# A change to a kernel

A Trainium2 kernel in raw Bass for eight cores. Each change is traced through the code before it is run; then its result is given, and at the end why.

## The inputs

From the reference program:

~~~python
D_MODEL = 1024
BATCH = 8
SEQ = 2048
DEPTH = 1
DEC_BATCH = 128
DEC_SEQ = 8
PAST_LEN = 16384
PAGE_SIZE = 128
RET_HEADS = 4
RET_DK = D_MODEL // RET_HEADS
RET_DV = D_MODEL // RET_HEADS
RET_WIDTH = RET_HEADS * RET_DV
RET_CHUNK = 128
ROPE_BASE = 10000.0
CONV_DIM = D_MODEL
CONV_WIDTH = 3
MEM_LEN = 256
MEM_HEADS = 4
MEM_HEAD_DIM = D_MODEL // MEM_HEADS
MEM_WIDTH = MEM_HEADS * MEM_HEAD_DIM
N_BRANCH = 3
EPS = 1e-6
IN_SIZES = (RET_HEADS * RET_DK, RET_HEADS * RET_DK, RET_WIDTH, RET_WIDTH,
            CONV_DIM, CONV_DIM, CONV_DIM, CONV_DIM,
            MEM_WIDTH, MEM_WIDTH, N_BRANCH * D_MODEL)
IN_TOTAL = sum(IN_SIZES)
kernel_name = 'hybrid_retention_shortconv_memxattn_step'
def setup_inputs(seed: int = 0) -> dict:
    key = jax.random.key(seed)
    ks = jax.random.split(key, 24)
    f32 = jnp.float32
    nrm = lambda k, s, sc: jax.random.normal(k, s, f32) * sc
    return {
        'x_prompt': nrm(ks[0], (BATCH, SEQ, D_MODEL), 1.0),
        'x_sample': nrm(ks[1], (DEC_BATCH, DEC_SEQ, D_MODEL), 1.0),
        'state_ret': nrm(ks[2], (DEPTH, DEC_BATCH, RET_HEADS, RET_DK, RET_DV), 0.5),
        'state_conv': nrm(ks[3], (DEPTH, DEC_BATCH, CONV_WIDTH - 1, CONV_DIM), 1.0),
        'cache_mem_k': nrm(ks[4], (DEPTH, DEC_BATCH, MEM_LEN, MEM_HEADS, MEM_HEAD_DIM), 1.0),
        'cache_mem_v': nrm(ks[5], (DEPTH, DEC_BATCH, MEM_LEN, MEM_HEADS, MEM_HEAD_DIM), 1.0),
        'mem_prompt': nrm(ks[6], (BATCH, MEM_LEN, D_MODEL), 1.0),
        'norm_g': 1.0 + nrm(ks[7], (DEPTH, D_MODEL), 0.02),
        'w_in': nrm(ks[8], (DEPTH, D_MODEL, IN_TOTAL), D_MODEL ** -0.5),
        'b_gate': nrm(ks[9], (DEPTH, N_BRANCH * D_MODEL), 0.02),
        'ret_norm_g': 1.0 + nrm(ks[10], (DEPTH, RET_HEADS, RET_DV), 0.02),
        'conv_w': nrm(ks[11], (DEPTH, CONV_WIDTH, CONV_DIM), CONV_WIDTH ** -0.5),
        'conv_b': nrm(ks[12], (DEPTH, CONV_DIM), 0.02),
        'w_ret_o': nrm(ks[13], (DEPTH, RET_WIDTH, D_MODEL), RET_WIDTH ** -0.5),
        'w_conv_o': nrm(ks[14], (DEPTH, CONV_DIM, D_MODEL), CONV_DIM ** -0.5),
        'w_mem_o': nrm(ks[15], (DEPTH, MEM_WIDTH, D_MODEL), MEM_WIDTH ** -0.5),
        'w_out': nrm(ks[16], (DEPTH, D_MODEL, D_MODEL), D_MODEL ** -0.5),
        'mem_norm_g': 1.0 + nrm(ks[17], (DEPTH, D_MODEL), 0.02),
        'w_mem_kv': nrm(ks[18], (DEPTH, D_MODEL, 2 * MEM_WIDTH), D_MODEL ** -0.5),
        'final_norm_g': 1.0 + nrm(ks[19], (D_MODEL,), 0.02),
    }
~~~

## The kernel

This version passes the check below. Parts that the changes do not touch are left out, as marked.

~~~python
import contextlib
import numpy as np
import concourse.bass as bass
import concourse.mybir as mybir
from concourse.bass_utils import run_bass_kernel_spmd
F32 = mybir.dt.float32
BF16 = mybir.dt.bfloat16
AF = mybir.ActivationFunctionType
ALU = mybir.AluOpType
AX = mybir.AxisListType
NCORES = 8
D = 1024
LP = 2048
NB = 16
LS = 8
NS = NB * LS
NT = LP + NS
NTILE = NT // 128
PAST = 16384
EPS = 1e-6
# ... lines 21 to 23 left out
class Tally:
# ... lines 25 to 35 left out
    def up(self, *key):
        return self._count(1, key)
    def dma(self, *key):
        return self._count(16, key)
    def at(self, *key):
        return self.sem, self.numbers[key] if self.final else self.numbers.get(key, 1)
    def end(self):
        return self.sem, max(self.numbers.values(), default=1)
def _consts():
# ... lines 45 to 56 left out
    epsC = EPS * np.exp(-2.0 * lg64[None, :] * (j[:, None] + 1.0))
# ... lines 58 to 111 left out
def _program(numbers, final):
# ... lines 113 to 130 left out
    yp = dout("yp", [LP, D]); ys = dout("ys", [NS, D])
# ... lines 132 to 134 left out
    with contextlib.ExitStack() as es:
        def sb(name, shape, dt=F32):
            return es.enter_context(nc.sbuf_tensor(name, list(shape), dt))
        def tally(name, beside=None):
            sem = None if beside else es.enter_context(nc.semaphore(name))
            return Tally(sem, numbers.setdefault(name, {}), final, beside)
# ... lines 141 to 148 left out
        epsb = sb("epsb", [128, 2])
        svec = sb("svec", [128, 64]); hbg = sb("hbg", [128, 24])
        ssb = sb("ssb", [128, 64])
# ... lines 152 to 156 left out
        def F(off, n, parts=128):
            return work[0:parts, off:off + n]
        def H(off, n, parts=128):
            return work[0:parts, off:off + n // 2].bitcast(BF16)
        c_in = tally("c_in"); svec_mm = tally("svec_mm"); gx_mm = tally("gx_mm"); dve_const = tally("dve_const"); pool_const = tally("pool_const")
        g_in = tally("g_in")
        w_in = [tally("w_in%d" % i) for i in range(NSLOT)]
        x_in = [tally("x_in%d" % i) for i in range(6)]
        x_sq = tally("x_sq"); x_var = tally("x_var"); x_rstd = tally("x_rstd", x_var); x_norm = tally("x_norm")
        x_tr = tally("x_tr"); x_lo = tally("x_lo"); x_hi = tally("x_hi")
        sc_in = tally("sc_in"); sc_mm = tally("sc_mm"); sc_out = tally("sc_out")
        cv_mm = tally("cv_mm"); cu_out = tally("cu_out"); pre_out = tally("pre_out"); cv_out = tally("cv_out")
        halo = tally("halo"); tap1 = tally("tap1"); tap2 = tally("tap2", tap1); silu_out = tally("silu_out")
        cb_out = tally("cb_out"); ob_cv = tally("ob_cv"); tail_mm = tally("tail_mm"); tail_out = tally("tail_out")
        tail_in = tally("tail_in"); o_nc = tally("o_nc")
        m_in = [tally("m_in%d" % i) for i in range(2)]; m_sq = tally("m_sq", x_sq); m_var = tally("m_var", x_var); m_rstd = tally("m_rstd", x_var)
        m_norm = tally("m_norm", x_norm); m_tr = tally("m_tr"); m_out = tally("m_out", x_norm)
        kv_mm = tally("kv_mm"); kv_sb = tally("kv_sb"); kv_stg = tally("kv_stg")
        o_kv = [tally("o_kv%d" % i) for i in range(2)]
        y_mm = tally("y_mm"); gl_mm = tally("gl_mm"); gl_out = tally("gl_out"); y_out = tally("y_out"); merged = tally("merged")
        ring_in = [tally("ring_in%d" % i) for i in range(4)]
        mz = tally("mz")
        mq_mm = tally("mq_mm"); mq_out = tally("mq_out"); mg_mm = tally("mg_mm"); mg_th = tally("mg_th"); mg_out = tally("mg_out")
        sq_mm = tally("sq_mm"); sq_out = tally("sq_out"); sg_mm = tally("sg_mm"); sg_th = tally("sg_th")
        sc_sum = tally("sc_sum"); s_max = tally("s_max"); sgs_out = tally("sgs_out", s_max); s_exp = tally("s_exp"); s_rec = tally("s_rec", s_max); s_p = tally("s_p", s_max)
        sp_tr = tally("sp_tr"); sp_out = tally("sp_out", s_max); so_out = tally("so_out", s_max); sf_tr = tally("sf_tr"); sf_out = tally("sf_out")
        at_mm = tally("at_mm"); at_max = tally("at_max"); at_exp = tally("at_exp"); at_rec = tally("at_rec", at_max); at_p = tally("at_p", at_max)
        pt_tr = tally("pt_tr"); pt_out = tally("pt_out"); av_mm = tally("av_mm"); av_out = tally("av_out")
        hc_in = tally("hc_in"); mask_in = tally("mask_in"); masks_in = tally("masks_in")
        cs_in = [tally("cs_in%d" % i) for i in range(2)]
        ss_in = [tally("ss_in%d" % i) for i in range(6)]; o_nrs = [tally("o_nrs%d" % i) for i in range(6)]
        r_mm = tally("r_mm"); r_prod = tally("r_prod"); r_rot = tally("r_rot");
        vg_mm = tally("vg_mm"); v_out = tally("v_out"); rg_silu = tally("rg_silu")
        kt_tr = tally("kt_tr"); kt_out = tally("kt_out"); rs_mm = tally("rs_mm"); rs_out = tally("rs_out")
        o_mm = tally("o_mm"); st_mm = tally("st_mm"); st_out = tally("st_out"); st_bf = tally("st_bf"); o_nrp = tally("o_nrp")
        o_sq = tally("o_sq"); o_var = tally("o_var"); o_rstd = tally("o_rstd", o_var); o_norm = tally("o_norm")
        ot_tr = tally("ot_tr"); ot_out = tally("ot_out")
        sr_mm = tally("sr_mm"); sr_prod = tally("sr_prod"); sr_rot = tally("sr_rot"); sv_mm = tally("sv_mm"); sg_out = tally("sg_out", rg_silu)
        rss_mm = tally("rss_mm"); rss_out = tally("rss_out"); qs_out = tally("qs_out", rss_out); kts_tr = tally("kts_tr"); kts_out = tally("kts_out")
        kd_out = tally("kd_out"); ss_bf = tally("ss_bf"); sx_mm = tally("sx_mm"); sk_mm = tally("sk_mm"); ss_new = tally("ss_new")
# ... lines 197 to 203 stand in the diff
        hb = [early[:, 12288 + i * 1024:12288 + (i + 1) * 1024] for i in range(4)]
        t_cu = [F(i * 512, 512) for i in range(2)]
        t_cv = [F(1024 + i * 512, 512) for i in range(3)]
        t_th = [F(2560 + i * 512, 512) for i in range(3)]
        pre = [F(4096 + i * 516, 514) for i in range(4)]
        preS = [F(6160 + i * 160, 160).rearrange("p (b r) -> p b r", r=10) for i in range(2)]
        scT = F(6480, 256).rearrange("p (c r) -> p c r", c=8)
        tl = F(6736, 272).rearrange("p (c r) -> p c r", c=8)
        memx = [F(7008 + i * 1024, 1024) for i in range(2)]
        memb = [H(9056 + i * 512, 1024) for i in range(2)]
        sctm = F(10080, 1024, 32)
        svt = F(11104, 128, 64)
        xjunk = H(11360, 1024)
        grow = F(12000, 1024, 1); onef = F(13024, 128, 1)
        tst = F(12000, 1024, 34)
        memT = H(13024, 2048).rearrange("p (k m) -> p k m", k=8)
        KT = H(14048, 2048).rearrange("p (k m) -> p k m", k=8)
        Vp = H(15072, 2048).rearrange("p (t d) -> p t d", t=2)
        stg = [F(4096 + i * 512, 512) for i in range(2)]
        t_gl = [F(i * 512, 512) for i in range(4)]
        t_gl2 = [F(11776 + i * 512, 512) for i in range(4)]
        t_y2 = [gaux[:, i * 512:(i + 1) * 512] for i in range(2)]
        mq = [H(i * 512, 1024) for i in range(2)]
        mp = [H(1024 + i * 512, 1024) for i in range(2)]
        mpt = [H(2048 + i * 512, 1024) for i in range(2)]
        mg = [F(3072 + i * 512, 512) for i in range(4)]
        qms = H(5120, 1024); pms = H(10752, 1024)
        kvf = [H(6144 + i * 1024, 2048) for i in range(4)]
        kvr = [v.rearrange("p (j c m) -> p j c m", j=4, c=2) for v in kvf]
        gs = [F(10240, 256), F(11296, 256)]; Ps = H(10496, 256); osb = H(10624, 256)
        nmx = [F(11264 + i * 8, 4) for i in range(2)]
        rdx = [F(11268 + i * 8, 4) for i in range(2)]
        nm_s = F(11280, 1); rd_s = F(11281, 1)
        tmp = [F(i * 512, 512) for i in range(4)]
        rq = [H(2048, 1024), H(3072, 1024)]; rk = H(2560, 1024)
        vtm = H(3584, 1024).rearrange("p (c e) -> p c e", c=4)
        kdt = H(4096, 1024).rearrange("p (x e) -> p x e", x=8)
        onb = H(4608, 1024).rearrange("p (c e) -> p c e", c=4)
        stm = H(5120, 512)
        gate = [F(5376 + i * 256, 256) for i in range(5)]
# ... lines 244 to 259 left out
        fx = [F(2048 + i * 1024, 1024) for i in range(6)]
        fsq = [H(8192, 1024), H(11008, 1024)]
        wo = [H(11776 + i * 2048, 4096).rearrange("p (k n) -> p k n", k=8) for i in range(2)]
        gfin = F(15872, 1024)
# ... lines 264 to 696 left out
        def pe_last(pe):
# ... lines 698 to 726 left out
            for t in range(10, NTILE):
                pe_final(pe, t)
        def pe_final(pe, t):
# ... lines 730 to 736 left out
            for j in range(2):
                if t >= 2:
                    pe.wait_ge(*f_add.at(t - 2, j))
                mm8(pe, bank[4 + 2 * (t % 2) + j][:], lambda k: mgd[:, k, t * 128:(t + 1) * 128], lambda k: wo[j][:, k, :]).then_inc(*f_mm.up(t, j))
        def wait_wo(pe, j):
            pe.wait_ge(*wo_in.at(1))
        def scalar(act):
# ... lines 744 to 749 left out
            for i, (c, g) in enumerate(items):
# ... lines 751 to 755 left out
                if g == 1 and 2 <= c < 4:
                    t = c - 2
                    act.wait_ge(*m_in[t].at(t))
                    act.activation(out=memb[t], in_=memx[t], func=AF.Square, scale=1.0 / 32, accum_out=ssb[:, 16 + t:17 + t]).then_inc(*m_sq.up(t))
# ... lines 760 to 769 left out
                act.activation(out=v3(t_cv[i % 3][:, 0:n]), in_=cur, func=AF.Identity, bias=cbias[:, c:c + 1], scale=cw[:, 2, c:c + 1]).then_inc(*cv_out.up(i))
# ... lines 771 to 780 left out
        def act_xsq(act, t):
            act.wait_ge(*x_in[t % 6].at(t))
            if t > 0:
                act.wait_ge(*x_sq.at(t - 1))
            if t >= 6:
                act.wait_ge(*x_var.at(t - 6))
            act.activation(out=xjunk, in_=xbuf[t % 6], func=AF.Square, scale=1.0 / 32, accum_out=ssb[:, t % 6:t % 6 + 1]).then_inc(*x_sq.up(t))
        def act_xstat(act, i):
            for t in (2 * i + 6, 2 * i + 7):
                if t < NTILE:
# ... lines 791 to 808 left out
        def act_pgroup(act, b, q):
# ... lines 810 to 815 left out
            act.activation(out=t[:, 0:n], in_=pbank(b, q, 1)[:, 0:n], func=AF.Tanh, bias=hbg[:, col:col + 1], scale=0.5).then_inc(*gl_out.up(b, q))
        def act_mq(act, i):
            for d in range(2):
# ... lines 819 to 821 left out
                act.activation(out=mq[i % 2][:, d * 512:d * 512 + 512], in_=bank[mnum['q', (i, d)] % 2][:], func=AF.Copy, scale=1.0 / 16).then_inc(*mq_out.up(i, d))
        def act_mg(act, i, e):
# ... lines 824 to 828 left out
            act.activation(out=mg[(i % 2) * 2 + e], in_=bank[mnum['g', (i, e)] % 2][:], func=AF.Tanh, scale=0.5).then_inc(*mg_th.up(i, e))
        def act_msq(act, h):
# ... lines 831 to 834 left out
            for d in range(2):
                ins = act.activation(out=diag(qms, d), in_=four(bank[mnum['sq', (h,)] % 2][:, d * 128:d * 128 + 128]), func=AF.Copy, scale=1.0 / 16)
# ... lines 837 to 840 left out
            act.activation(out=gs[h % 2], in_=bank[mnum['sg', (h,)] % 2][:, 0:256], func=AF.Tanh, scale=0.5).then_inc(*sg_th.up(h))
        def act_mem(act):
# ... lines 843 to 847 left out
            for i in range(16):
# ... lines 849 to 851 left out
                for c in range(4):
# ... lines 853 to 856 left out
                    act.activation(out=mp[i % 2][:, c * 256:(c + 1) * 256], in_=bank[2 + c // 2][:, (c % 2) * 256:(c % 2) * 256 + 256], func=AF.Exp,
                                   bias=nmx[i % 2][:, c:c + 1], scale=1.0, accum_out=rdx[i % 2][:, c:c + 1]).then_inc(*at_exp.up(i, c))
                if i < 15:
                    act_mq(act, i + 1)
                    act_mg(act, i + 1, 0)
                    if g == 2:
                        act.wait_ge(*s_max.at(h))
                        act.activation(out=Ps, in_=bank[7][:, 0:256], func=AF.Exp, bias=nm_s, scale=1.0, accum_out=rd_s).then_inc(*s_exp.up(h))
# ... lines 865 to 887 left out
        def act_squares(act, s):
            for c in range(4):
# ... lines 890 to 892 left out
                act.activation(out=scr[c % 2], in_=bank[4 + c // 2][:, (c % 2) * 256:(c % 2) * 256 + 256], func=AF.Square, scale=1.0 / 16,
                               accum_out=o_stat[s % 2][:, c:c + 1]).then_inc(*o_sq.up(s, c))
        def act_vg(act, s, c):
# ... lines 896 to 899 left out
            act.activation(out=vtm[:, c, :], in_=bank[c][:, 0:256], func=AF.Copy, scale=kdecC[:, s // 4:s // 4 + 1]).then_inc(*v_out.up(s, c))
# ... lines 901 to 906 left out
        def act_ot(act, s):
            h, g = s // 4, s % 4
            act.wait_ge(*ot_tr.at(s))
            for e in range(2):
                act.activation(out=ob[:, h * 2 + e, sl(g)], in_=bankh[7][:, e * 512:(e + 1) * 512], func=AF.Copy, scale=gretT[:, h * 2 + e:h * 2 + e + 1]).then_inc(*ot_out.up(s, e))
        def act_ssq(act, h):
# ... lines 913 to 917 left out
            for e in range(2):
                act.activation(out=sxq[:, e * 128:(e + 1) * 128], in_=bank[6][:, e * 128:(e + 1) * 128], func=AF.Square, scale=1.0 / 16).then_inc(*sx_sq.up(h, e))
        def act_sroot(act, h):
# ... lines 921 to 923 left out
            act.activation(out=srs, in_=bank[6][:, 256:384], func=AF.Sqrt, bias=epsb[:, 0:1], scale=1.0).then_inc(*sx_root.up(h))
# ... lines 925 to 950 left out
                    act_squares(act, s - 1)
                    act_sample(act, 4 * s - 3)
                act_vg(act, s, 0)
                if s > 0:
                    act_sample(act, 4 * s - 2)
                act_vg(act, s, 1)
                if s > 0:
                    act_sample(act, 4 * s - 1)
                act_vg(act, s, 2)
                act_kt(act, s)
                act_vg(act, s, 3)
                if g == 0:
                    act_svg(act, h)
                if s > 0:
                    act_ot(act, s - 1)
        def act_last(act):
            act_state(act, 15, 0)
            act_state(act, 15, 1)
            act_sample(act, 60)
            for g in range(5):
                n = width(g)
                for c in range(8):
                    q = g * 8 + c
                    act.wait_ge(*gl_mm.at(0, q))
                    if q >= 4:
                        act.wait_ge(*y_out.at(0, q - 4))
                    elif q == 0:
                        act.wait_ge(*r_rot.at(15, 1, 1))
                    act.activation(out=u_gl[q % 4][:, 0:n], in_=bank[2 * (q % 2) + 1][:, 0:n], func=AF.Tanh, bias=hbg[:, c:c + 1], scale=0.5).then_inc(*gl_out.up(0, q))
                    if g == 0:
                        if c == 0:
                            act_state(act, 15, 2)
                        if c < 3:
                            act_sample(act, 61 + c)
                        if c == 2:
                            act_squares(act, 15)
                        if c == 6:
                            act_ot(act, 15)
                            act_ssq(act, 3)
                        if c == 7:
# ... lines 991 to 998 stand in the diff
                act.wait_ge(*f_sq.at(t - 2))
            elif t == 0:
                act.wait_ge(*rs_out.at(15))
                act.wait_ge(*o_mm.at(15, 1))
            act.activation(out=fsq[t % 2], in_=fx[t % 6], func=AF.Square, scale=1.0 / 32, accum_out=ssb[:, 24 + t % 6:25 + t % 6]).then_inc(*f_sq.up(t))
        def vector(dve):
            dve.wait_ge(*c_in.at('ident'))
            dve.tensor_copy(out=idb[:], in_=idf[:]).then_inc(*dve_const.up('idb'))
            dve.wait_ge(*svec_mm.at())
            dve.tensor_copy(out=svec[:], in_=bank[0][:, 0:64]).then_inc(*dve_const.up('svec0'))
            dve.wait_ge(*dve_const.at('svec0'))
            dve.tensor_scalar(out=hbg[:], in0=bg, scalar1=0.5, scalar2=None, op0=ALU.mult).then_inc(*dve_const.up('svec'))
            dve.wait_ge(*gx_mm.at())
            for j in range(2):
                ins = dve.tensor_copy(out=gaux[:, j * 512:(j + 1) * 512], in_=bank[1 + j][:])
            ins.then_inc(*dve_const.up('gain'))
            dve.wait_ge(*dve_const.at('gain'))
            dve_xnorm(dve, 0)
            dve_xnorm(dve, 1)
            dve_xnorm(dve, 2)
            dve_xhi(dve, 1)
            dve_xnorm(dve, 3)
            dve_xhi(dve, 3)
            for i, (c, g) in enumerate(items):
                n = width(g)
                def v3(a):
                    return a if g < 4 else a.rearrange("p (b t) -> p b t", t=8)
                if g < 4:
                    p = pre[i % 4]
                    cur, m1, m2 = p[:, 2:514], p[:, 1:513], p[:, 0:512]
                else:
                    p = preS[c % 2]
                    cur, m1, m2 = p[:, :, 2:10], p[:, :, 1:9], p[:, :, 0:8]
                q = 4 * i
                tc = t_cv[i % 3][:, 0:n]
                if 0 < i < 7:
                    dve_xnorm(dve, 2 * i + 4)
                if 0 < i < 6:
                    dve_xnorm(dve, 2 * i + 5)
                dve.wait_ge(*cv_mm.at(i, 1))
# ... lines 1039 to 1047 left out
                dve.tensor_tensor(out=cur, in0=v3(bank[(q + 1) % 6][:, 0:n]), in1=v3(t_cu[i % 2][:, 0:n]), op=ALU.mult).then_inc(*pre_out.up(i))
# ... lines 1049 to 1054 left out
                if g == 2 and 2 <= c < 4:
# ... lines 1056 to 1058 left out
                    dve.scalar_tensor_tensor(out=memb[t], in0=memx[t], scalar=ssb[:, 16 + t:17 + t], in1=gaux[:], op0=ALU.mult, op1=ALU.mult).then_inc(*m_norm.up(t))
                dve.wait_ge(*cv_out.at(i))
                dve.wait_ge(*halo.at(i))
                dve.scalar_tensor_tensor(out=v3(tc), in0=m1, scalar=cw[:, 1, c:c + 1], in1=v3(tc), op0=ALU.mult, op1=ALU.add).then_inc(*tap1.up(i))
# ... lines 1063 to 1069 left out
                dve.scalar_tensor_tensor(out=v3(tc), in0=m2, scalar=cw[:, 0, c:c + 1], in1=v3(tc), op0=ALU.mult, op1=ALU.add).then_inc(*tap2.up(i))
                dve.wait_ge(*tap2.at(i))
                dve.wait_ge(*cv_mm.at(i, 2))
                dve.tensor_tensor(out=tc, in0=bank[(q + 2) % 6][:, 0:n], in1=tc, op=ALU.mult).then_inc(*cb_out.up(i))
# ... lines 1074 to 1078 left out
        def dve_xnorm(dve, t):
# ... lines 1080 to 1082 left out
            dve.scalar_tensor_tensor(out=hb[t % 4], in0=xbuf[t % 6], scalar=ssb[:, t % 6:t % 6 + 1], in1=gaux[:], op0=ALU.mult, op1=ALU.mult).then_inc(*x_norm.up(t))
# ... lines 1084 to 1102 left out
        def dve_pgroup(dve, b, q):
# ... lines 1104 to 1108 left out
            if b == 1:
                dve.scalar_tensor_tensor(out=mgd[:, c, sl(g)], in0=t_gl[q % 4][:, 0:n], scalar=1.0, in1=y, op0=ALU.add, op1=ALU.mult).then_inc(*y_out.up(b, q))
            else:
                if q >= 2:
                    dve.wait_ge(*merged.at(b, q - 2))
                dve.scalar_tensor_tensor(out=t_y2[q % 2][:, 0:n], in0=t_gl2[q % 4][:, 0:n], scalar=1.0, in1=y, op0=ALU.add, op1=ALU.mult).then_inc(*y_out.up(b, q))
        def dve_mg(dve, i, e):
            t = mg[(i % 2) * 2 + e]
            dve.wait_ge(*mg_th.at(i, e))
            dve.scalar_tensor_tensor(out=t, in0=t, scalar=1.0, in1=bank[mnum['g', (i, e)] % 2][:], op0=ALU.add, op1=ALU.mult).then_inc(*mg_out.up(i, e))
        def dve_msg(dve, h):
            dve.wait_ge(*sg_th.at(h))
            dve.scalar_tensor_tensor(out=gs[h % 2], in0=gs[h % 2], scalar=1.0, in1=bank[mnum['sg', (h,)] % 2][:, 0:256], op0=ALU.add, op1=ALU.mult).then_inc(*sgs_out.up(h))
        def dve_mem(dve):
# ... lines 1123 to 1125 left out
            for i in range(16):
# ... lines 1127 to 1135 left out
                dve.reciprocal(out=rdx[i % 2], in_=rdx[i % 2]).then_inc(*at_rec.up(i))
                dve.wait_ge(*at_rec.at(i))
                for c in range(4):
                    dve.tensor_scalar(out=P[:, c * 256:(c + 1) * 256], in0=P[:, c * 256:(c + 1) * 256], scalar1=rdx[i % 2][:, c:c + 1], scalar2=0.5,
                                      op0=ALU.mult, op1=ALU.mult).then_inc(*at_p.up(i, c))
# ... lines 1141 to 1153 left out
                if g == 2:
                    dve.wait_ge(*s_exp.at(h))
                    dve.reciprocal(out=rd_s, in_=rd_s).then_inc(*s_rec.up(h))
                    dve.wait_ge(*s_rec.at(h))
                    dve.tensor_scalar(out=Ps, in0=Ps, scalar1=rd_s, scalar2=0.5, op0=ALU.mult, op1=ALU.mult).then_inc(*s_p.up(h))
                if g == 3:
# ... lines 1160 to 1163 left out
                    dve.tensor_tensor(out=osb, in0=bank[7][:, 0:256], in1=gs[h % 2], op=ALU.mult).then_inc(*so_out.up(h))
                for e in range(2):
# ... lines 1166 to 1169 left out
                    dve.tensor_tensor(out=ob[:, h * 2 + e, sl(g)], in0=bank[4 + e][:], in1=mg[(i % 2) * 2 + e], op=ALU.mult).then_inc(*av_out.up(i, e))
# ... lines 1171 to 1181 left out
        def dve_state(dve, s, c):
# ... lines 1183 to 1192 left out
            else:
                dve.wait_ge(*(st_out.at(s, c - 1) if c > 0 else st_out.at(s - 1, 3)))
                dve.scalar_tensor_tensor(out=S32[c % 2], in0=S32[1 - c % 2], scalar=CDC[h], in1=bank[4 + c % 2][:], op0=ALU.mult, op1=ALU.add).then_inc(*st_out.up(s, c))
        def dve_rot(dve, s, x):
# ... lines 1197 to 1205 left out
            dve.tensor_tensor(out=tmp[0], in0=p1, in1=cs, op=ALU.mult).then_inc(*r_prod.up(s, x, 0))
            dve.tensor_tensor(out=tmp[1], in0=p2, in1=sn, op=ALU.mult).then_inc(*r_prod.up(s, x, 1))
            dve.tensor_tensor(out=tmp[2], in0=p1, in1=sn, op=ALU.mult).then_inc(*r_prod.up(s, x, 2))
            dve.tensor_tensor(out=tmp[3], in0=p2, in1=cs, op=ALU.mult).then_inc(*r_prod.up(s, x, 3))
        def dve_srot(dve, h):
# ... lines 1211 to 1216 left out
            for i, (d, tab) in enumerate(((0, cs), (1, sn), (0, sn), (1, cs))):
                dve.tensor_tensor(out=tmp[i][:, 0:256].rearrange("p (x t) -> p x t", x=2), in0=b4[:, :, d, :], in1=tab, op=ALU.mult).then_inc(*sr_prod.up(h, i))
        def dve_sscore(dve, h):
# ... lines 1220 to 1224 left out
            dve.tensor_tensor(out=stmS, in0=bank[6][:, 384:512], in1=maskSf, op=ALU.mult).then_inc(*rss_out.up(h))
            for d in range(2):
                ins = dve.tensor_tensor(out=rqdS[:, d * 128:(d + 1) * 128].rearrange("p (b t) -> p b t", t=8), in0=rS[:, d, 0, :].rearrange("p (b t) -> p b t", t=8),
                                        in1=qdecS[:, h, :].unsqueeze(1).to_broadcast([128, NB, 8]), op=ALU.mult)
            ins.then_inc(*qs_out.up(h))
        def dve_snorm(dve, h):
            dve.wait_ge(*sx_root.at(h))
            dve.reciprocal(out=srs, in_=srs).then_inc(*sx_rstd.up(h))
# ... lines 1233 to 1235 left out
            for e in range(2):
                dve.scalar_tensor_tensor(out=snorm[:, e * 128:(e + 1) * 128], in0=bank[6][:, e * 128:(e + 1) * 128], scalar=gretT[:, h * 2 + e:h * 2 + e + 1],
                                         in1=srs, op0=ALU.mult, op1=ALU.mult).then_inc(*sx_norm.up(h, e))
        def dve_norm(dve, s):
# ... lines 1240 to 1242 left out
            for c in range(4):
                ins = dve.scalar_tensor_tensor(out=onb[:, c, :], in0=bank[4 + c // 2][:, (c % 2) * 256:(c % 2) * 256 + 256], scalar=o_rs[s % 2][:, c:c + 1],
                                               in1=gate[(4 * s + c) % 5], op0=ALU.mult, op1=ALU.mult)
            ins.then_inc(*o_norm.up(s))
        def dve_sample(dve, n):
            dve.wait_ge(*sk_mm.at(n))
            dve.scalar_tensor_tensor(out=Ss32[n % 6], in0=Ss32[n % 6], scalar=CDS[n // 16], in1=bank[7][:], op0=ALU.mult, op1=ALU.add).then_inc(*ss_new.up(n))
        def dve_ret(dve):
            for s in range(16):
# ... lines 1252 to 1258 left out
                        dve_snorm(dve, h - 1)
                dve_rot(dve, s, 1)
                if s > 0:
                    dve_sample(dve, 4 * s - 4)
                    dve_norm(dve, s - 1)
                    dve_sample(dve, 4 * s - 3)
                if g == 0:
                    dve_srot(dve, h)
                if s > 0:
                    dve_sample(dve, 4 * s - 2)
                    dve_sample(dve, 4 * s - 1)
                dve.wait_ge(*rs_mm.at(s))
                if g == 0:
                    dve.wait_ge(*mask_in.at(h))
                dve.tensor_tensor(out=stm.rearrange("p (c t) -> p c t", c=4), in0=bank[5][:].rearrange("p (c t) -> p c t", c=4),
                                  in1=maskC[h % 2].unsqueeze(1).to_broadcast([128, 4, 128]), op=ALU.mult).then_inc(*rs_out.up(s))
                dve_state(dve, s, 0)
                dve_state(dve, s, 1)
                if g == 0:
                    dve_sscore(dve, h)
        def dve_last(dve):
            for g in range(5):
                n = width(g)
                for c in range(8):
                    q = g * 8 + c
                    dve.wait_ge(*gl_out.at(0, q))
                    if q >= 4:
                        dve.wait_ge(*merged.at(0, q - 4))
                    dve.scalar_tensor_tensor(out=u_y[q % 4][:, 0:n], in0=u_gl[q % 4][:, 0:n], scalar=1.0, in1=bank[2 * (q % 2)][:, 0:n],
                                             op0=ALU.add, op1=ALU.mult).then_inc(*y_out.up(0, q))
                    if g == 0:
                        if c < 2:
                            dve_state(dve, 15, 2 + c)
                        if c < 4:
                            dve_sample(dve, 60 + c)
                        if c == 3:
                            dve_norm(dve, 15)
                        if c == 7:
                            dve_snorm(dve, 3)
                    elif c % 2 and g < 4 and 4 * g + c // 2 >= 6:
# ... lines 1299 to 1308 stand in the diff
            if t > 0:
                dve_fnorm(dve, t - 1)
        def dve_fnorm(dve, t):
            s = ssb[:, 24 + t % 6:25 + t % 6]
            dve.wait_ge(*f_rstd.at(t))
            if t == 0:
                dve.wait_ge(*g_in.at('final'))
            dve.scalar_tensor_tensor(out=fx[t % 6], in0=fx[t % 6], scalar=s, in1=gfin, op0=ALU.mult, op1=ALU.mult).then_inc(*f_out.up(t))
        def w_load(pool, i):
            if i >= NBLK:
                return
            if i >= NSLOT:
                pool.wait_ge(*w_last(i - NSLOT))
            pool.dma_start(out=wsl[i % NSLOT][:].rearrange("p k n -> p (k n)"), in_=wb[i]).then_inc(*w_in[i % NSLOT].dma(i))
        def w_last(i):
            if i < W_P1:
                return cv_mm.at(inum[i, 4], 3)
            if i < W_MEM:
                j = (i - W_P1) // 2
                return gl_mm.at(1, j * 10 + 9) if (i - W_P1) % 2 == 0 else kv_mm.at(j * 2 + 1)
            if i < W_P2:
                h = i - W_MEM
                return mg_mm.at(4 * h + 3, 1)
            if i < W_RET:
                return gl_mm.at(2, (i - W_P2) * 10 + 9)
            if i < W_P0:
                s = (i - W_RET) // 2 * 4 + 3
                return r_mm.at(s, 1) if (i - W_RET) % 2 == 0 else vg_mm.at(s, 3)
            assert False
        def ring_fill(pool, G):
            if G >= 32:
                return
            if G >= 4:
                pool.wait_ge(*sc_sum.at((G - 4) // 8, (G - 4) % 8))
            h, L = G // 8, G % 8
            pool.dma_start(out=kvf[G % 4], in_=(cmk if L < 4 else cmv)[h, L % 4]).then_inc(*ring_in[G % 4].dma(G))
        def gpsimd(pool):
            pool.memset(ones[:], 1.0)
            pool.memset(mhalf[:], -0.5)
            pool.memset(onef, 1.0)
            pool.memset(epsb[:], EPS).then_inc(*pool_const.up())
# ... lines 1350 to 1354 left out
            for i, (c, g) in enumerate(items):
# ... lines 1356 to 1374 left out
                for t in (2 * i + 6, 2 * i + 7) if i else (4, 5, 6, 7):
                    if t < NTILE:
                        pool_xrstd(pool, t)
                if g == 1 and 2 <= c < 4:
                    t = c - 2
                    s = ssb[:, 16 + t:17 + t]
                    pool.wait_ge(*m_sq.at(t))
                    pool.tensor_scalar(out=s, in0=s, scalar1=EPS, scalar2=None, op0=ALU.add).then_inc(*m_var.up(t))
# ... lines 1383 to 1394 left out
                pool.tensor_tensor(out=ob[:, c, sl(g)], in0=t_cv[i % 3][:, 0:n], in1=t_th[i % 3][:, 0:n], op=ALU.mult).then_inc(*ob_cv.up(i))
# ... lines 1396 to 1406 left out
            for i in range(16):
                h, g = i // 4, i % 4
                if i == 15:
                    ring_fill(pool, h * 8 + 6 + 4)
                    ring_fill(pool, h * 8 + 7 + 4)
                    continue
# ... lines 1413 to 1419 left out
        def pool_xrstd(pool, t):
            s = ssb[:, t % 6:t % 6 + 1]
            pool.wait_ge(*x_sq.at(t))
            pool.tensor_scalar(out=s, in0=s, scalar1=EPS, scalar2=None, op0=ALU.add).then_inc(*x_var.up(t))
            pool.wait_ge(*x_var.at(t))
            pool.tensor_tensor(out=s, in0=s, in1=mhalf[:, 0:1], op=ALU.pow).then_inc(*x_rstd.up(t))
        def pool_project(pool, w0):
            b = 2
            for j in range(4):
                for c in range(2):
                    for g in range(5):
# ... lines 1431 to 1434 left out
                        pool.tensor_tensor(out=m, in0=t_y2[q % 2][:, 0:n], in1=m, op=ALU.add).then_inc(*merged.up(b, q))
                w_load(pool, w0 + j + NSLOT)
        def pool_rot(pool, s, x):
# ... lines 1438 to 1447 left out
            pool.tensor_tensor(out=dst[:, 512:1024], in0=tmp[2], in1=tmp[3], op=ALU.add).then_inc(*r_rot.up(s, x, 1))
        def pool_rstd(pool, s):
            pool.wait_ge(*o_sq.at(s, 3))
            pool.tensor_tensor(out=o_rs[s % 2], in0=o_stat[s % 2], in1=epsC[:, s // 4:s // 4 + 1].to_broadcast([128, 4]), op=ALU.add).then_inc(*o_var.up(s))
            pool.wait_ge(*o_var.at(s))
            pool.tensor_tensor(out=o_rs[s % 2], in0=o_rs[s % 2], in1=mhalf[:, 0:4], op=ALU.pow).then_inc(*o_rstd.up(s))
        def pool_frstd(pool, t):
            s = ssb[:, 24 + t % 6:25 + t % 6]
            pool.wait_ge(*f_sq.at(t))
            pool.tensor_scalar(out=s, in0=s, scalar1=EPS, scalar2=None, op0=ALU.add).then_inc(*f_var.up(t))
            pool.wait_ge(*f_var.at(t))
            pool.tensor_tensor(out=s, in0=s, in1=mhalf[:, 0:1], op=ALU.pow).then_inc(*f_rstd.up(t))
        def pool_kdm(pool, m):
# ... lines 1461 to 1467 left out
            pool.tensor_tensor(out=kdmall, in0=ktS.unsqueeze(1).to_broadcast([128, 4, 256]),
                               in1=rmd[:, 4 * m:4 * m + 4].unsqueeze(2).to_broadcast([128, 4, 256]), op=ALU.mult).then_inc(*kd_out.up(m))
        def pool_srot(pool, h):
# ... lines 1471 to 1473 left out
            for d in range(2):
                pool.wait_ge(*sr_prod.at(h, 2 * d + 1))
                pool.tensor_tensor(out=rS[:, d, :, :].rearrange("p x t -> p (x t)"), in0=tmp[2 * d][:, 0:256], in1=tmp[2 * d + 1][:, 0:256],
                                   op=ALU.add if d else ALU.subtract).then_inc(*sr_rot.up(h, d))
        def pool_sob(pool, h):
            for e in range(2):
                pool.wait_ge(*sx_norm.at(h, e))
                pool.tensor_tensor(out=ob[:, h * 2 + e, LP:NT], in0=snorm[:, e * 128:(e + 1) * 128], in1=sgate[h % 2][:, e * 128:(e + 1) * 128],
                                   op=ALU.mult).then_inc(*sx_ob.up(h, e))
        def pool_ret(pool):
            for s in range(16):
                h, g = s // 4, s % 4
                if s > 0 and g != 1:
                    pool_kdm(pool, s - 1)
                pool_rot(pool, s, 0)
                if g == 1:
                    pool_kdm(pool, s - 1)
                if s > 0:
                    pool_rstd(pool, s - 1)
                pool_rot(pool, s, 1)
                if g == 1 and h > 0:
                    pool_sob(pool, h - 1)
                if g == 0:
                    pool_srot(pool, h)
                if h > 0 and g in (1, 2):
                    w_load(pool, W_RET + 2 * h - 3 + g + NSLOT)
        def pool_last(pool):
            pool_kdm(pool, 15)
            w_load(pool, W_RET + 6 + NSLOT)
            w_load(pool, W_RET + 7 + NSLOT)
            for g in range(5):
                n = width(g)
                for c in range(8):
                    q = g * 8 + c
                    m = mgd[:, c, sl(g)]
                    pool.wait_ge(*y_out.at(0, q))
                    pool.tensor_tensor(out=m, in0=u_y[q % 4][:, 0:n], in1=m, op=ALU.add).then_inc(*merged.up(0, q))
                    if g == 0 and c == 4:
                        for j in range(2):
                            pool.wait_ge(*sx_mm.at(63))
                            if j == 0:
                                pool.wait_ge(*ss_new.at(63))
                                for i in range(6):
                                    pool.wait_ge(*o_nrs[i].end())
                            pool.dma_start(out=wo[j].rearrange("p k n -> p (k n)"), in_=wb[W_OUT + j]).then_inc(*wo_in.dma(j))
                    if g == 0 and c == 3:
                        pool_rstd(pool, 15)
                    if g == 0 and c == 7:
# ... lines 1522 to 1528 stand in the diff
            sp.dma_start(out=svt[0:24, :], in_=b_gate.rearrange("(j p) -> j p", p=128)).then_inc(*c_in.dma('bg'))
            sp.dma_start(out=svt[24:32, :], in_=conv_b.rearrange("(c p) -> c p", p=128)).then_inc(*c_in.dma('cb'))
            sp.dma_start(out=svt[32:40, :], in_=ret_norm_g.rearrange("(c p) -> c p", p=128)).then_inc(*c_in.dma('rg'))
            sp.dma_start(out=svt[40:64, :], in_=conv_w.rearrange("t (c p) -> (t c) p", p=128)).then_inc(*c_in.dma('cw'))
            sp.dma_start(out=idf[:], in_=c_ident).then_inc(*c_in.dma('ident'))
            sp.dma_start(out=grow, in_=norm_g.rearrange("(o d) -> o d", o=1)).then_inc(*g_in.dma('x'))
            for t in range(NTILE):
                if t >= 6:
                    sp.wait_ge(*x_norm.at(t - 6))
                elif t == 4:
                    sp.wait_ge(*w_in[0].at(0))
                sp.dma_start(out=xbuf[t % 6], in_=xtile_src(t)).then_inc(*x_in[t % 6].dma(t))
                if t == 8:
                    sp.dma_start(out=sctm, in_=sconv).then_inc(*sc_in.dma())
            sp.wait_ge(*x_norm.at(NTILE - 1))
            sp.dma_start(out=gaux[:], in_=mem_norm_g.partition_broadcast(128)).then_inc(*g_in.dma('mem'))
            for t in range(2):
                sp.dma_start(out=memx[t], in_=memp[t * 128:(t + 1) * 128, :]).then_inc(*m_in[t].dma(t))
            sp.wait_ge(*tail_out.at(0))
            sp.wait_ge(*tail_out.at(1))
            sp.dma_start(out=ncp, in_=tst[0:2, :]).then_inc(*o_nc.dma('p'))
            sp.dma_start(out=ncs, in_=tst[2:34, :]).then_inc(*o_nc.dma('s'))
            for n in range(8):
                j, x = n // 2, n % 2
                sp.wait_ge(*kv_stg.at(n))
                if j < 2:
                    ch = j * 4 + x * 2
                    sp.dma_start(out=nmk[ch * 128:(ch + 2) * 128, :].rearrange("(c p) m -> p c m", p=128),
                                 in_=stg[x].rearrange("p (c m) -> p c m", c=2)).then_inc(*o_kv[x].dma(n))
                else:
                    sp.dma_start(out=nmv[x * 128:(x + 1) * 128, (j - 2) * 512:(j - 1) * 512], in_=stg[x]).then_inc(*o_kv[x].dma(n))
            sp.wait_ge(*av_out.at(15, 1))
            sp.wait_ge(*sf_out.at(3))
            sp.wait_ge(*sc_sum.at(3, 7))
            cos_sin(sp, 0)
            sp.dma_start(out=csS[:, 0:128], in_=c_cos[:, LP:NT]).then_inc(*hc_in.dma('cos'))
            sp.dma_start(out=csS[:, 128:256], in_=c_sin[:, LP:NT]).then_inc(*hc_in.dma('sin'))
            sp.dma_start(out=rmd, in_=c_rmd).then_inc(*hc_in.dma('rmd'))
            sp.dma_start(out=epsC, in_=c_epsC).then_inc(*hc_in.dma('eps'))
            sp.dma_start(out=kdecC, in_=c_kdecC).then_inc(*hc_in.dma())
            head_tables(sp, 0)
            sp.wait_ge(*y_out.at(2, 39))
            for n in range(4):
                ss_load(sp, n)
            for s in range(17):
                h, g = s // 4, s % 4
                if s < 15:
                    cos_sin(sp, s + 1)
                if g == 0 and s > 0:
                    sp.wait_ge(*st_out.at(s - 1, 3))
                    sp.dma_start(out=nrp[h - 1], in_=S32[1]).then_inc(*o_nrp.dma(h - 1))
                if g == 2 and h < 3:
                    head_tables(sp, h + 1)
                if s > 0:
                    for n in range(4 * s - 4, 4 * s):
                        sp.wait_ge(*ss_new.at(n))
                        sp.dma_start(out=nrs[n % 16, n // 16], in_=Ss32[n % 6]).then_inc(*o_nrs[n % 6].dma(n))
                        ss_load(sp, n + 4)
            sp.wait_ge(*o_norm.at(15))
            sp.wait_ge(*ot_tr.at(15))
            sp.wait_ge(*o_nrp.at(3))
            for t in range(6):
# ... lines 1591 to 1601 stand in the diff
            sp.wait_ge(*o_nrp.end())
            for i in range(6):
                sp.wait_ge(*o_nrs[i].end())
            for i in range(6):
                sp.wait_ge(*o_x[i].end())
        def head_tables(sp, h):
            if h > 1:
                sp.wait_ge(*rs_out.at(4 * h - 5))
            sp.dma_start(out=maskC[h % 2], in_=c_maskC[h]).then_inc(*mask_in.dma(h))
            if h > 0:
                sp.wait_ge(*rss_out.at(h - 1))
            sp.dma_start(out=maskSf, in_=c_maskSf[h]).then_inc(*masks_in.dma(h))
        def cos_sin(sp, s):
            if s >= 2:
                sp.wait_ge(*r_prod.at(s - 2, 1, 3))
            sp.dma_start(out=csb[s % 2][:, 0:512], in_=c_cos[:, sl(s % 4)]).then_inc(*cs_in[s % 2].dma(s, 'cos'))
            sp.dma_start(out=csb[s % 2][:, 512:1024], in_=c_sin[:, sl(s % 4)]).then_inc(*cs_in[s % 2].dma(s))
        def ss_load(sp, n):
            if n >= 64:
                return
            if n >= 6:
                sp.wait_ge(*o_nrs[n % 6].at(n - 6))
            sp.dma_start(out=Ss32[n % 6], in_=sret[n % 16, n // 16]).then_inc(*ss_in[n % 6].dma(n))
        block = es.enter_context(nc.Block())
        block.tensor(tensor)
        block.scalar(scalar)
        block.vector(vector)
        block.gpsimd(gpsimd)
        block.sync(sync)
    return nc, consts
_CACHE = {}
def kernel(x_prompt, x_sample, state_ret, state_conv, cache_mem_k, cache_mem_v, mem_prompt,
           norm_g, w_in, b_gate, ret_norm_g, conv_w, conv_b, w_ret_o, w_conv_o, w_mem_o,
           w_out, mem_norm_g, w_mem_kv, final_norm_g):
    f = lambda a: np.ascontiguousarray(np.asarray(a, dtype=np.float32))
    if 'nc' not in _CACHE:
        _CACHE['nc'] = build_nc()
    nc, consts = _CACHE['nc']
    shared = {
        "norm_g": f(norm_g).reshape(D), "b_gate": f(b_gate).reshape(3072),
# ... lines 1642 to 1666 left out
    y_prompt = np.stack([R[c]["yp"] for c in range(NCORES)], 0).reshape(8, LP, D)
    y_sample = np.concatenate([R[c]["ys"].reshape(NB, LS, D) for c in range(NCORES)], 0)
# ... lines 1669 to 1676 left out
~~~

## The check

Each version is built for the chip and then run in the instruction-level simulator with its race detector on. The run must end, and the outputs must be finite and agree with the reference within bounds. A version can fail by a data race, a semaphore race, a deadlock, NaN or inf, wrong values, a read of memory that it has not written, or a refusal by the build. The simulator fills memory that was never written with NaN and refuses most reads of bytes that still belong to an earlier tile. The race detector takes semaphore waits and drains, with what follows from them, as order. Queue order serves between TensorE's matmuls and transposes, except in the row-tile case below; on another engine it does not order a compute instruction's write after an earlier compute instruction's read, whatever the distance. It also counts as data races, when nothing orders them, two engines on one PSUM bank and 32-partition quadrant, reads included; two matmuls from different row tiles of one tiling mode into one bank and quadrant; and two Pool instructions in which different Q7 cores both read or both write the same 16 partitions, the cores being counted from each operand's start partition. A wait on an engine's compute instruction covers its earlier compute instructions. Most reads of SBUF or PSUM bytes last written under another tensor's name are refused, padding included.

## Change 1, to the kernel above

~~~diff
--- before.py
+++ after.py
@@ -197,7 +197,7 @@
         sx_sq = tally("sx_sq"); sx_ss = tally("sx_ss"); sx_root = tally("sx_root", sx_sq); sx_rstd = tally("sx_rstd"); sx_norm = tally("sx_norm", sx_rstd); sx_ob = tally("sx_ob")
         f_in = [tally("f_in%d" % i, x_in[i]) for i in range(6)]
         f_mm = tally("f_mm"); f_add = tally("f_add"); f_sq = tally("f_sq", x_sq); f_var = tally("f_var", o_rstd); f_rstd = tally("f_rstd", o_rstd)
-        f_out = tally("f_out", f_add); wo_in = tally("wo_in")
+        f_out = tally("f_out", f_add); z_out = tally("z_out"); z_sq = tally("z_sq", x_sq); z_var = tally("z_var", f_add); z_root = tally("z_root", x_sq); z_rstd = tally("z_rstd", f_add); wo_in = tally("wo_in")
         o_x = [tally("o_x%d" % i) for i in range(6)]
         early = mgd[:].rearrange("p k t -> p (k t)")
         xbuf = [early[:, i * 2048:(i + 1) * 2048].bitcast(F32) for i in range(6)]
@@ -991,8 +991,22 @@
                             act_sroot(act, 3)
                     elif c % 2 and g < 4 and 4 * g + c // 2 >= 6:
                         act_final(act, 4 * g + c // 2 - 6)
-            for t in range(10, NTILE):
+            act.activation(out=ssb[:, 36:37], in_=epsb[:, 0:1], func=AF.Sqrt)
+            for t in range(10, NTILE - 1):
                 act_final(act, t)
+            act_flast(act)
+        def act_flast(act):
+            t = NTILE - 1
+            act.wait_ge(*f_sq.at(t - 2))
+            for j in range(2):
+                act.wait_ge(*f_add.at(t, j))
+                act.activation(out=fsq[t % 2][:, j * 512:(j + 1) * 512], in_=fx[t % 6][:, j * 512:(j + 1) * 512], func=AF.Square, scale=1.0 / 32,
+                               accum_out=ssb[:, 32 + j:33 + j]).then_inc(*z_sq.up(j))
+            act.wait_ge(*z_sq.at(1))
+            act.wait_ge(*z_var.at())
+            act.activation(out=ssb[:, 34:35], in_=ssb[:, 33:34], func=AF.Sqrt, bias=ssb[:, 32:33], scale=1.0).then_inc(*z_root.up())
+            act.wait_ge(*f_out.at(t, 1))
+            act.dma_start(out=ys[:, 512:1024], in_=fx[t % 6][:, 512:1024]).then_inc(*z_out.dma())
         def act_final(act, t):
             act.wait_ge(*f_add.at(t, 1))
             if t >= 2:
@@ -1299,10 +1313,21 @@
                         dve_final(dve, 4 * g + c // 2 - 6)
             for t in range(10, NTILE):
                 dve_final(dve, t)
-            dve_fnorm(dve, NTILE - 1)
+            dve_flast(dve)
+        def dve_flast(dve):
+            t = NTILE - 1
+            dve.wait_ge(*z_root.at())
+            dve.reciprocal(out=ssb[:, 35:36], in_=ssb[:, 34:35]).then_inc(*z_rstd.up())
+            dve.wait_ge(*z_rstd.at())
+            for j in range(2):
+                xh = fx[t % 6][:, j * 512:(j + 1) * 512]
+                dve.scalar_tensor_tensor(out=xh, in0=xh, scalar=ssb[:, 35:36], in1=gfin[:, j * 512:(j + 1) * 512], op0=ALU.mult, op1=ALU.mult).then_inc(*f_out.up(t, j))
         def dve_final(dve, t):
             dve.wait_ge(*f_in[t % 6].at(t))
             for j in range(2):
+                if t == NTILE - 1 and j == 1:
+                    dve.wait_ge(*z_sq.at(0))
+                    dve.tensor_scalar(out=ssb[:, 32:33], in0=ssb[:, 32:33], scalar1=EPS, scalar2=None, op0=ALU.add).then_inc(*z_var.up())
                 xh = fx[t % 6][:, j * 512:(j + 1) * 512]
                 dve.wait_ge(*f_mm.at(t, j))
                 dve.scalar_tensor_tensor(out=xh, in0=bank[4 + 2 * (t % 2) + j][:], scalar=0.5, in1=xh, op0=ALU.mult, op1=ALU.add).then_inc(*f_add.up(t, j))
@@ -1522,7 +1547,7 @@
                         pool_sob(pool, 3)
                     if g > 0 and c % 2 and g < 4 and 4 * g + c // 2 >= 6:
                         pool_frstd(pool, 4 * g + c // 2 - 6)
-            for t in range(10, NTILE):
+            for t in range(10, NTILE - 1):
                 pool_frstd(pool, t)
         def sync(sp):
             sp.dma_start(out=qdecS[:].rearrange("p h i -> p (h i)"), in_=c_qdecS.rearrange("h i -> (h i)").partition_broadcast(128)).then_inc(*c_in.dma('qdecS'))
@@ -1591,11 +1616,16 @@
                 sp.dma_start(out=fx[t], in_=xtile_src(t)).then_inc(*f_in[t].dma(t))
             sp.dma_start(out=gfin, in_=final_norm_g.partition_broadcast(128)).then_inc(*g_in.dma('final'))
             for t in range(NTILE):
+                if t == NTILE - 1:
+                    sp.wait_ge(*f_out.at(t, 0))
+                    sp.dma_start(out=ys[:, 0:512], in_=fx[t % 6][:, 0:512]).then_inc(*o_x[t % 6].dma(t, 0))
+                    continue
                 sp.wait_ge(*f_out.at(t))
-                sp.dma_start(out=yp[t * 128:(t + 1) * 128, :] if t < 16 else ys, in_=fx[t % 6]).then_inc(*o_x[t % 6].dma(t))
+                sp.dma_start(out=yp[t * 128:(t + 1) * 128, :], in_=fx[t % 6]).then_inc(*o_x[t % 6].dma(t))
                 if t >= 2 and t + 4 < NTILE:
                     sp.wait_ge(*o_x[(t - 2) % 6].at(t - 2))
                     sp.dma_start(out=fx[(t + 4) % 6], in_=xtile_src(t + 4)).then_inc(*f_in[(t + 4) % 6].dma(t + 4))
+            sp.wait_ge(*z_out.at())
             sp.wait_ge(*o_nc.end())
             sp.wait_ge(*o_kv[0].end())
             sp.wait_ge(*o_kv[1].end())
~~~

### Trace

1. The diff, hunk by hunk.
   - Tallies: `z_out` gets its own semaphore. `z_sq` and `z_root` share `x_sq`'s; `z_var` and `z_rstd` share `f_add`'s.
   - ScalarE: a dummy `Sqrt` into ssb column 36; `act_final` stops at t=15; `act_flast` handles t=16 in two 512-column halves, with ssb columns 32 to 34 and a DMA of `ys[:, 512:1024]`.
   - VectorE: `dve_fnorm(16)` becomes `dve_flast`; `dve_final(16)` gains an EPS add on column 32 between its halves.
   - Pool: `pool_frstd(16)` removed.
   - Sync: tile 16 stores only `ys[:, 0:512]`; a final wait on `z_out` is added.

2. Shared semaphores. Can an increment arrive from another engine, or out of order? On `x_sq`: `x_sq`, `m_sq`, `f_sq`, `z_sq` and `z_root` are all incremented by activations. Printed increments are 17 for x, 2 for m and now 16 for f (t = 0..15), so `z_sq(0)` is 36, `z_sq(1)` 37 and `z_root` 38, in ScalarE program order. On `f_add`: `f_add`, `f_out`, `z_var` and `z_rstd` are all VectorE instructions. Around the end the order is f_add(16,0), z_var, f_add(16,1), f_out(15), z_rstd, f_out(16,0), f_out(16,1). The Trainium skill's PSUM page gives these two engines strict FIFO queues, so a threshold names one prefix of one engine's work. No second producer appears.

3. Semaphore supply. Counting the printed non-`beside` tallies gives about 137 plus NSLOT, and one more for `z_out`. The Trainium skill gives 256 per NeuronCore. NSLOT and any reserve are not printed, but one more is a small growth.

4. Deadlock. The chain for t=16:
   - VectorE does f_add(16,0) after `f_in[4].at(16)` and `f_mm(16,0)`, then stops at `z_sq.at(0)`.
   - ScalarE reaches `act_flast` after f_sq(15), which needs only f_add(15,1), already earlier on VectorE. It waits for f_sq(14) and f_add(16,0), then runs z_sq(0).
   - VectorE resumes: z_var, f_add(16,1), then `dve_fnorm(15)`, which needs f_rstd(15). Pool's loop `range(10, NTILE - 1)` still includes 15, and it needs only f_sq(15).
   - ScalarE runs z_sq(1), waits for z_var, and issues z_root.
   - VectorE in `dve_flast` gets z_root, issues the reciprocal and both halves. ScalarE waits for f_out(16,1) and starts its DMA.
   Every wait points to work that precedes it in this chain. No cycle. TensorE for t=16 needs f_add(14,j), before all of this.

5. Removed waits. Who still expects f_sq(16), f_rstd(16) or f_out(16)? `pool_frstd(16)` and `dve_fnorm(16)` were the printed readers and both are gone. Sync takes the `continue` branch at t=16 before `f_out.at(t)`, so key (16) is never asked for; it asks for (16, 0), which `f_out.up(t, j)` provides. The refill block skipped by `continue` requires t+4 < 17, false at 16. Closed.

6. ssb columns. x uses 0..5, m 16..17, f 24..29; new 32..36, within 64. Are 32 and 33 read before being written? The existing columns are reused every six tiles with no reset, so `accum_out` overwrites: column 32 is written by z_sq(0), 33 by z_sq(1), 34 by z_root, 35 by the reciprocal. Column 36 is written only by the dummy and read by nothing. Could a left-out name alias 32..36? Not printed. Any retention statistic would in any case be used by VectorE up to `dve_snorm(3)`, and ScalarE has waited on f_add values that come after it.

7. Column 32 in detail. ScalarE writes it (z_sq(0)); VectorE rewrites it after `dve.wait_ge(*z_sq.at(0))`; ScalarE reads it as bias after `act.wait_ge(*z_var.at())`. During the VectorE rewrite ScalarE's z_sq(1) writes column 33 only, different bytes. Column 33 is read on the engine that wrote it, and the Vector page warns that a ScalarE accumulator output used by the next operation can be stale; `act.wait_ge(*z_sq.at(1))` provides the semaphore for that. Closed.

8. Columns 34 and 35. The reciprocal follows `z_root.at()`. The scale reads column 35 after `dve.wait_ge(*z_rstd.at())`, a real completion wait on the same engine, which the DRAIN alone would not replace.

9. `fx[4]` (16 % 6 = 4). Load 16 is issued by sync at trip t=12, after `o_x[4].at(10)`. VectorE f_add(16,j) updates the halves in place; ScalarE squares half j after `f_add.at(t, j)`. `dve_flast` rewrites both halves: the square reads must be finished, and z_root (38) covers 36 and 37. Its own earlier f_add writes are covered by the z_rstd wait, whose number lies above f_add(16,1) on the same semaphore. `gfin` was waited on at t=0 with `g_in.at('final')`, on this engine.

10. `fsq[0]`, 1024 bf16 columns. z_sq(0) and z_sq(1) write disjoint halves; the earlier writer is f_sq(14), covered by `f_sq.at(t - 2)`. f_sq(15) writes fsq[1]. No overlap is unordered.

11. The dummy activation. It reads `epsb[:, 0:1]`, written once by Pool's memset with `pool_const`. ScalarE's earlier `act_sroot` reads the same column; the wait that covers it is in left-out lines, earlier on this queue (or the dependence lies through Pool work that ScalarE has since consumed: act_final(9) needs f_add(9,1), which follows `dve_fnorm(8)` and its wait on Pool's f_rstd(8), long after the memset). That second path is printed, so the read is ordered. Its write has no increment, but no later access touches column 36.

12. PSUM. f_add(16,j) reads banks 4 and 5 after f_mm(16,j). The new ScalarE instructions touch SBUF only, and the tanh readers of banks 1 and 3 are before the loop. The EPS add only delays VectorE while TensorE has no later tile to write. No bank conflict.

13. Stores. Sync sends columns 0..511 after f_out(16,0); ScalarE sends 512..1023 after f_out(16,1). VectorE writes half 1 while the first DMA reads half 0: disjoint bytes. The DRAM halves of `ys` are disjoint and together cover it. DMA from ScalarE's queue is HWDGE, which the Trainium skill allows. `o_x[4]` gets its third group of 16 only after its second was waited on; `o_x[4].end()` waits for it, and `sp.wait_ge(*z_out.at())` waits for the other. The run cannot end before either half lands.

14. Values. Each half gives the sum of (x/32)², together sum x²/1024, the mean over D. `Sqrt(col33 + col32)` with column 32 already holding + EPS equals sqrt(mean + EPS), and its reciprocal replaces pow(-0.5). EPS is added once. The scalar page's loose sqrt budget has a measured maximum of 58 ULP, small for float32 outputs; the Rsqrt function it warns about is not used. `reciprocal` runs on VectorE, as that page advises. Operands are [128,1] fp32 in SBUF, starting at partition 0: legal.

15. Weighing. No fault is found. The riskiest new access is the in-place scale of `fx[4]` in `dve_flast` against ScalarE's square reads; `dve.wait_ge(*z_root.at())` closes it, with `z_rstd` closing the same-engine read. The column 32 exchange between the engines is closed by `z_sq.at(0)` and `z_var.at()`. What remains is in unseen lines: the `Tally` body and the semaphore total. The forecast is a pass.

Verdict before the run: it passes the check (chance of passing: 91 in 100).

### Result

The version passed the check. It also gave the right result on a Trainium2 chip.

## Why change 1 passed

A near version deadlocked:

~~~text
DeadlockException: Deadlock detected!
simulate(): machine quiescent with 5 timeline(s) still parked — deadlock:
  Core 0: ACT waits for DVE, DVE waits for SP, SP waits for ACT.
  Core 0: ACT is stuck at I-10800 (EventSemaphore, just before kernel.py:1017): f_add (Sem233) is 29 and must be >= 31. DVE I-13200 (TensorScalarPtr, kernel.py:1333) would add 1, but comes 2 instructions after I-13198, where DVE is stuck; 24 more instructions would add to it.
[cut]
~~~

From that version to this one:

~~~diff
--- before.py
+++ after.py
@@ -198,5 +198,5 @@
         f_in = [tally("f_in%d" % i, x_in[i]) for i in range(6)]
         f_mm = tally("f_mm"); f_add = tally("f_add"); f_sq = tally("f_sq", x_sq); f_var = tally("f_var", o_rstd); f_rstd = tally("f_rstd", o_rstd)
-        f_out = tally("f_out", f_add); z_sq = tally("z_sq", x_sq); z_var = tally("z_var", f_add); z_root = tally("z_root", x_sq); z_rstd = tally("z_rstd", f_add); wo_in = tally("wo_in")
+        f_out = tally("f_out", f_add); z_out = tally("z_out"); z_sq = tally("z_sq", x_sq); z_var = tally("z_var", f_add); z_root = tally("z_root", x_sq); z_rstd = tally("z_rstd", f_add); wo_in = tally("wo_in")
         o_x = [tally("o_x%d" % i) for i in range(6)]
         early = mgd[:].rearrange("p k t -> p (k t)")
@@ -1007,5 +1007,5 @@
             act.activation(out=ssb[:, 34:35], in_=ssb[:, 33:34], func=AF.Sqrt, bias=ssb[:, 32:33], scale=1.0).then_inc(*z_root.up())
             act.wait_ge(*f_out.at(t, 1))
-            act.dma_start(out=ys[:, 512:1024], in_=fx[t % 6][:, 512:1024]).then_inc(*o_x[t % 6].dma(t, 1))
+            act.dma_start(out=ys[:, 512:1024], in_=fx[t % 6][:, 512:1024]).then_inc(*z_out.dma())
         def act_final(act, t):
             act.wait_ge(*f_add.at(t, 1))
@@ -1626,4 +1626,5 @@
                     sp.wait_ge(*o_x[(t - 2) % 6].at(t - 2))
                     sp.dma_start(out=fx[(t + 4) % 6], in_=xtile_src(t + 4)).then_inc(*f_in[(t + 4) % 6].dma(t + 4))
+            sp.wait_ge(*z_out.at())
             sp.wait_ge(*o_nc.end())
             sp.wait_ge(*o_kv[0].end())
~~~

`Tally` gives each increment its number as the program is built (the `_count` body is left out; the message fits this), and `block.scalar(scalar)` comes before `block.sync(sync)`. A tally fed by two engines is therefore numbered in build order, whatever order the increments land in.

The near version ended `act_flast` with `.then_inc(*o_x[t % 6].dma(t, 1))`. For t = 16 that is `o_x[4]`, and it took 16, so sync's store 4 became 32. Store 4 alone supplies 16. Sync therefore parks at `sp.wait_ge(*o_x[(t - 2) % 6].at(t - 2))` in trip 6 and never issues load 10. VectorE then parks at `dve.wait_ge(*f_in[t % 6].at(t))` for t = 10, and ScalarE at `act.wait_ge(*f_add.at(t, 1))` in `act_final(10)`.

The message agrees. f_out(8) is count 29 and f_add(10,1) is 31. I-13200 is likely f_add(10,0), and it plus 24 more make the total 54.

Here `.then_inc(*z_out.dma())` counts on a semaphore with one producer, so `o_x[4]` is numbered by sync alone: 16, 32, 48. `sp.wait_ge(*z_out.at())` holds the run's end for the second half, which `o_x[4].end()` no longer covers.

The trace in hindsight. The forecast was right. Steps 2 and 13 decided it: one engine per shared semaphore, then the waits on both stores. The trace never said that counts follow build order, the reason `z_out` is separate here.

Step 4 is false in "needs only f_add(15,1)": `act_final(15)` also waits for f_sq(13), which is earlier on the same engine. Step 11 is false in "f_add(9,1), which follows `dve_fnorm(8)`": f_add(9,1) is count 28 and f_out(8) is 29, so it follows `dve_fnorm(7)`. f_rstd(7) still orders the memset. Step 7 is false in "During the VectorE rewrite ScalarE's z_sq(1) writes column 33 only": z_sq(1) waits for f_add(16,1), count 50, and z_var is count 49, so the rewrite has ended before z_sq(1) starts.

The pass settles step 3's semaphore total and step 6's aliasing doubt, both of which rested on left-out lines.

To carry over. When a second engine starts to increment a tally whose numbers are assigned at build time, compare the order in which the engines are built with the order in which their increments land, for every wait on that tally; a semaphore of its own, with its own final wait, avoids the mismatch.
